# A change to a kernel

A Trainium2 kernel in raw Bass. Each change is traced through the code before it is run; then its result is given, and at the end why.

## The inputs

From the reference program:

~~~python
D_MODEL = 1024
BATCH = 1
SEQ = 1024
DEPTH = 1
GRID_W = 64
CTX_LEN = 256
N_HEADS = 8
N_KV_HEADS = 2
HEAD_DIM = 64
GROUP = N_HEADS // N_KV_HEADS
ATTN_W = N_HEADS * HEAD_DIM
KV_W = N_KV_HEADS * HEAD_DIM
WINDOW = 128
BLOCK = 128
HYENA_W = D_MODEL // 2
HYENA_ORDER = 2
FILTER_BANDS = 16
FILTER_EMB = 1 + 2 * FILTER_BANDS
FILTER_HIDDEN = 64
DECAY_TARGET = 1e-2
FAST_DECAY_PCT = 0.3
SLOW_DECAY_PCT = 1.5
ROPE_BASE = 10000.0
AXIS_ROT = HEAD_DIM // 2
N_EXPERTS = 16
EC_CAPACITY = 2
D_FF = 2048
N_BRANCHES = 2
EPS = 1e-6
NEG = -1e30
OFF_Q = 3 * HYENA_W
OFF_K = OFF_Q + ATTN_W
OFF_V = OFF_K + KV_W
OFF_G = OFF_V + KV_W
IN_W = OFF_G + N_BRANCHES * D_MODEL
kernel_name = 'hybrid_hyena_swa_ec_dit_layer'
~~~

The reference program's inputs, by name, type and shape:

~~~text
x: float32 [1, 1024, 1024]
c: float32 [1, 1024]
ctx: float32 [1, 256, 1024]
c_ctx: float32 [1024]
ada_w: float32 [1, 1024, 6144]
ada_b: float32 [1, 6144]
norm1: float32 [1, 1024]
norm2: float32 [1, 1024]
w_in: float32 [1, 1024, 4352]
conv_w: float32 [1, 3, 1536]
conv_b: float32 [1, 1536]
filt_w1: float32 [1, 33, 64]
filt_b1: float32 [1, 64]
filt_w2: float32 [1, 64, 64]
filt_b2: float32 [1, 64]
filt_w3: float32 [1, 64, 64]
filt_b3: float32 [1, 64]
filt_freq: float32 [1, 64]
filt_out: float32 [1, 64, 2048]
hyena_bias: float32 [1, 2, 512]
q_norm: float32 [1, 64]
k_norm: float32 [1, 64]
attn_sink: float32 [1, 8]
w_branch_a: float32 [1, 512, 1024]
w_branch_b: float32 [1, 512, 1024]
w_out: float32 [1, 1024, 1024]
router: float32 [1, 1024, 16]
w_gate: float32 [1, 16, 1024, 2048]
w_up: float32 [1, 16, 1024, 2048]
w_down: float32 [1, 16, 2048, 1024]
~~~

## The kernel

This version passes the check below. Parts that the changes do not touch are left out, as marked.

~~~python
from contextlib import ExitStack
import numpy as np
import concourse.bass as bass
from concourse import mybir
P = 128
D = 1024
L = 1024
LC = 256
KD = D // P
NT = L // P
NTC = LC // P
NTA = NT + NTC
LA = L + LC
HY = 512
NCH = HY // P
HC = HY // 2
# ... lines 17 to 25 left out
NE = 16
CAP = 2 * L // NE
AFF = 32 + NE
FF = 2048
BANDS = 16
EMB = 1 + 2 * BANDS
FH = 64
# ... lines 33 to 39 left out
GRID_W = 64
NG = NH + NKV
# ... lines 42 to 47 left out
U32 = mybir.dt.uint32
# ... lines 49 to 54 left out
G_UNITS = 2 * D // UW
UNITS = QKV_UNITS + HY_UNITS + G_UNITS
FH2 = FF // D
HU = 4
# ... lines 59 to 64 stand in the diff
def unit_column(u):
    if u < QKV_UNITS:
# ... lines 67 to 70 left out
def shape_constants():
# ... lines 72 to 76 left out
    lo, hi = np.log(1e-2) / 1.5, np.log(1e-2) / 0.3
# ... lines 78 to 80 left out
    row = np.repeat(np.arange(L // GRID_W, dtype=f), GRID_W)
    col = np.tile(np.arange(GRID_W, dtype=f), L // GRID_W)
    inv = (f(10000.0) ** (-np.arange(0, ROT, 2, dtype=f) / f(ROT))).astype(f)
    ang = np.concatenate([row[:, None] * inv, col[:, None] * inv], axis=-1).astype(f)
    fq = np.pi * (2 * np.arange(LQ)[None, :] + 1) / (2 * L)
    angles = [fq * (4 * np.arange(LQ)[:, None] + q) for q in range(4)]
    dft = np.stack([m for a in angles for m in (np.cos(a), np.sin(a))])
# ... lines 88 to 98 stand in the diff
        "rope_sin": np.sin(ang).astype(f),
        "dft": by_partition(np.concatenate([dft, -dft[6:8]])),
        "idft": by_partition(dft.transpose(0, 2, 1)),
    }
def build(nc, A, out):
    root = ExitStack()
    with root:
        taken = []
        def sem(name):
            taken.append(nc.alloc_semaphore(name=name))
            return taken[-1]
# ... lines 110 to 113 left out
        def scope(stack):
            def sb(name, shape, dt=F32):
                return stack.enter_context(nc.sbuf_tensor(name, shape, dt))
            def ps(name, shape, dt=F32):
                return stack.enter_context(nc.psum_tensor(name, shape, dt))
            return sb, ps
        g = {"nc": nc, "sem": sem, "scope": scope, "A": A, "out": out}
        sb, _ = scope(root)
# ... lines 122 to 126 left out
        g["ident"] = sb("ident", [P, P])
# ... lines 128 to 134 left out
        right, filters = ExitStack(), ExitStack()
        g["hid"] = right.enter_context(nc.sbuf_tensor("hid", [H2, L // 2], F32, side="right"))
        with ExitStack() as s12:
# ... lines 138 to 140 left out
            with ExitStack() as s:
# ... lines 142 to 166 left out
                g["tf"] = right.enter_context(nc.sbuf_tensor("dft_in", [P, 10, FC, LQ], F32, side="right"))
# ... lines 168 to 173 left out
        with ExitStack() as s:
# ... lines 175 to 183 left out
            with ExitStack() as below:
                sbw, _ = scope(below)
# ... lines 186 to 191 stand in the diff
            with ExitStack() as below:
                g["mT_hi"], g["mT_lo"] = (below.enter_context(nc.sbuf_tensor(n, [P, KD, L], F32R, side="right"))
# ... lines 194 to 199 stand in the diff
            g["idx"] = sbe("idx", [P, NE], U32)
            g["gate"] = sbe("gate", [P, NE])
            experts(g)
def three(pe, out, a_hi, a_lo, b_hi, b_lo, start, stop):
    pe.matmul(out, a_hi, b_hi, start=start, stop=False)
    pe.matmul(out, a_hi, b_lo, start=False, stop=False)
    return pe.matmul(out, a_lo, b_hi, start=False, stop=stop)
def front(g):
    nc, sem, A = g["nc"], g["sem"], g["A"]
    ident, ones, cols1, cols2, mod = g["ident"], g["ones"], g["cols1"], g["cols2"], g["mod"]
# ... lines 210 to 218 left out
    first, last = {}, {}
    for i, (u, _, _) in enumerate(groups):
        first.setdefault(u, i)
        last[u] = i + 1
# ... lines 223 to 227 left out
    with ExitStack() as s:
        sb, ps = g["scope"](s)
# ... lines 230 to 233 left out
        ssq, root, rstd = (sb(n, [P, NTA, NG]) for n in ("ssq", "q_root", "rstd"))
# ... lines 235 to 238 left out
        with ExitStack() as below:
            sbb, _ = g["scope"](below)
# ... lines 241 to 282 left out
        x_t, h_f, h_f_act, hi_ready, lo_ready = sem("x_t"), sem("h_f"), sem("h_f_act"), sem("h_hi_ready"), sem("h_lo_ready")
# ... lines 284 to 292 left out
        turned, part_hi, part_lo = sem("turned_early"), sem("turned_hi"), sem("turned_lo")
# ... lines 294 to 304 left out
        KEY_TILES = ((NT, NT + 1, 0, 1), (2, 3, 4, 5), (6, 7))
# ... lines 306 to 420 left out
                def high_part(u):
                    act.wait_ge(w_in[u % 2], 16 * (u // 2 + 1))
                    if u >= 2:
                        act.wait_ge(group_done, last[u - 2])
                    act.activation(w_hi[u % 2][:], w[:, u % 2], ACT.Copy).then_inc(w_hi_ready, 1)
# ... lines 426 to 597 left out
                def low_part(i):
                    h, k = GROUPS[i]
                    a, n = tokens(h)
                    dve.wait_ge(hi_ready, i + 1)
                    dve.tensor_tensor(h_lo[:, k, a:a + n], hf[:, i % 3, :n], h_hi[:, k, a:a + n].bitcast(F32),
                                      ALU.subtract).then_inc(lo_ready, 1)
# ... lines 604 to 887 left out
def inverse_root(dve, act_root, step, at, v, root, r, tmp, roots=1):
# ... lines 889 to 900 left out
    nc, sem, A = g["nc"], g["sem"], g["A"]
    ident, qkv = g["ident"], g["qkv"]
# ... lines 903 to 905 left out
        sb, ps = g["scope"](s)
# ... lines 907 to 921 left out
        p_q, p_w, p_c, p_o = (ps(n, [P, 512]) for n in ("p_turned", "p_window", "p_context", "p_o"))
# ... lines 923 to 933 left out
        def first_column(n):
            return 512 - P * len(blocks(n))
# ... lines 936 to 1093 left out
                def fill(count):
                    for _ in range(count):
                        pe.matmul(p_c[:], ident[:], qkv[:, 0, 0:512], start=True, stop=True)
# ... lines 1097 to 1197 left out
def class_sum(pe, out, table, x, c, first=True, last=True):
    for h in range(FC):
        mm = pe.matmul(out, table[:, h, P * c:P * c + P], x[:, h], start=first and h == 0, stop=last and h == FC - 1)
    return mm
def spectra(g, KS, ti):
    nc, sem, A = g["nc"], g["sem"], g["A"]
# ... lines 1204 to 1206 left out
        sb, ps = g["scope"](s)
# ... lines 1208 to 1211 left out
        pj = ps("p_k", [P, 4, 2, 512])
# ... lines 1213 to 1347 left out
def convolve(g, KS, ti):
    nc, sem, A = g["nc"], g["sem"], g["A"]
    ident, ya, tf = g["ident"], g["ya"], g["tf"]
    SETS = 2 * ORD
    N = SETS * FC
    with ExitStack() as s:
        sb, ps = g["scope"](s)
# ... lines 1355 to 1359 left out
        gate = sb("gate_in", [P, 2, L])
# ... lines 1361 to 1363 left out
        pj = ps("p_j", [P, 2, 512])
        p_b = ps("p_branch", [P, 2, 512])
# ... lines 1366 to 1371 left out
        step, spec_ready = sem("wave_step"), sem("spec_ready")
# ... lines 1373 to 1378 left out
        with nc.Block() as block:
# ... lines 1380 to 1537 left out
            def _(dve):
# ... lines 1539 to 1584 left out
                def gating(i):
# ... lines 1586 to 1588 left out
                    for j in range(2):
                        dve.tensor_tensor(ya[:, 2 * s_ + j, :].rearrange("p (n q) -> p n q", q=4),
                                          acc[:, j].rearrange("p q n -> p n q"),
                                          gate[:, j].rearrange("p (n q) -> p n q", q=4), ALU.mult).then_inc(gated, 1)
# ... lines 1593 to 1598 left out
def merge(g):
    nc, sem, A = g["nc"], g["sem"], g["A"]
    ident, mod, A2, ring = g["ident"], g["mod"], g["A2"], g["ring"]
# ... lines 1602 to 1607 left out
    with ExitStack() as s:
        sb, ps = g["scope"](s)
# ... lines 1610 to 1612 left out
        x_new = sb("x_new", [P, XB, D])
        second = slice(512, L)
        ya_lo = [g["ya_r"][:, c, second] for c in range(NCH)]
# ... lines 1616 to 1625 stand in the diff
        ss, rt, rs, tmp = (sb(n, [P, NT]) for n in ("ss2", "rt2", "rs2", "tmp2"))
        parts = sb("ss2_parts", [P, 2, NT])
        router = sb("router_w", [P, KD, NE])
        scaled, shift = sb("router_scaled", [P, KD, NE]), sb("router_shift", [P, NE])
# ... lines 1630 to 1635 stand in the diff
        mb_in = [sem(f"mb_in{i}") for i in range(2)]
        xr_in = [sem(f"xr_in{i}") for i in range(XB)]
# ... lines 1638 to 1643 left out
        v_step, rt_ready, xn_ready = sem("v2_step"), sem("rt2_ready"), sem("xn2_ready")
        h_ready = sem("h2_ready")
# ... lines 1646 to 1652 stand in the diff
        NO = KD
        jobs = [("m", i) for i in range(M)]
# ... lines 1655 to 1663 left out
        def half(n):
            return slice(512 * n, 512 * n + 512)
# ... lines 1666 to 1671 stand in the diff
                for i in range(M):
                    if i >= 2:
# ... lines 1674 to 1677 left out
                    if h == 0:
                        sp.dma_start(mb[:, i % 2], g["mb_dram"][P * j:P * j + P, :]).then_inc(mb_in[i % 2], 16)
# ... lines 1680 to 1685 stand in the diff
                        sp.wait_ge(x_stored[t % XB], 16 * (t // XB))
                        sp.wait_ge(xn_ready, t - XB + 1)
                        sp.wait_ge(job, n_job[("h", t - XB)])
                    sp.dma_start(x_new[:, t % XB], A["x"][0, P * t:P * t + P, :]).then_inc(xr_in[t % XB], 16)
# ... lines 1690 to 1702 left out
            def _(pe):
                def project(t, n):
# ... lines 1705 to 1710 left out
                    for k in range(KD):
                        if t == 0 and n == 0 and k in (0, 6, 7):
                            pe.wait_ge(wo_low, max(k + 1, 6))
                        at = slice(P * t, P * t + P)
# ... lines 1715 to 1718 left out
                for kind, t in jobs:
# ... lines 1720 to 1755 left out
                    else:
# ... lines 1757 to 1764 left out
                        for k in range(KD):
                            if k % 4 == 0:
                                pe.wait_ge(h_ready, 2 * t + k // 4 + 1)
                            mm = pe.matmul(logit_bank(t), h2[:, t % 2, k, :], scaled[:, k, :],
# ... lines 1769 to 1777 stand in the diff
                    act.activation(wo_hi[:, k, half(n)], wo[:, k, half(n)], ACT.Copy).then_inc(wo_high, 1)
                act.wait_ge(g["merge_in"], 48)
                for y, y_hi in ((ya, ya_hi), (yb, yb_hi)):
                    for c in range(NCH):
                        act.activation(y_hi[c], y[:, c, second], ACT.Copy).then_inc(y_high, 1)
                for i in range(M):
                    h, j = divmod(i, KD)
                    if i < KD:
                        for w, w_hi in ((wa, wa_hi), (wb, wb_hi)):
                            act.activation(w_hi[i], w[:, :, P * i:P * i + P], ACT.Copy).then_inc(w_high, 1)
# ... lines 1788 to 1796 left out
                    act.activation(mT_hi[:, j, half(h)], ta[:, i % 2], ACT.Copy).then_inc(mt_hi, 1)
                for k in range(NO):
                    out_high(k, 1)
                def square(t, n):
# ... lines 1801 to 1803 left out
                    act.activation(junk[:, half(n)], x_new[:, t % XB, half(n)], ACT.Square,
                                   accum_out=parts[:, n, t:t + 1]).then_inc(sq_ready, 1)
                def root(t):
                    act.wait_ge(v_step, 7 * t + 2)
                    act.activation(rt[:, t:t + 1], ss[:, t:t + 1], ACT.Sqrt).then_inc(rt_ready, 1)
                def turned(t, n):
# ... lines 1810 to 1831 left out
                root(NT - 1)
                turned(NT - 1, 1)
# ... lines 1834 to 1843 stand in the diff
                    column = slice(P * j, P * j + P)
                    pool.wait_ge(w_high, n + 1)
# ... lines 1846 to 1850 left out
            def _(dve):
                def out_low(k, n):
                    dve.wait_ge(wo_high, NO * n + k + 1)
                    dve.tensor_tensor(wo_lo[:, k, half(n)], wo[:, k, half(n)], wo_hi[:, k, half(n)].bitcast(F32),
                                      ALU.subtract).then_inc(wo_low, 1)
                def gated(i):
# ... lines 1857 to 1866 left out
                    second = mb[:, i % 2] if i < KD else b[:, 1]
# ... lines 1868 to 1907 left out
                def normed_rows(t):
                    dve.wait_ge(xnew_ready, 2 * t + 2)
                    if t >= 2:
                        dve.wait_ge(xn_stored[t % 2], 16 * (t // 2))
                    dve.tensor_scalar(xn[:, t % 2, :], x_new[:, t % XB, :], rs[:, t:t + 1], None, ALU.mult)\
                       .then_inc(xn_ready, 1)
# ... lines 1914 to 1933 left out
                dve.wait_ge(lg_ready, NT)
                dve.tensor_reduce(mxl[:], lg[:], AX, ALU.max).then_inc(sm_step, 1)
# ... lines 1936 to 1941 stand in the diff
                dve.reciprocal(sm[:], sm[:]).then_inc(sm_step, 1)
                dve.wait_ge(sm_step, 4)
                dve.wait_ge(aff_zero, 1)
                for h in range(2):
                    tiles = slice(h * NT // 2, (h + 1) * NT // 2)
# ... lines 1947 to 1955 stand in the diff
        w = g["A"]["w_gate"] if q < HU else g["A"]["w_up"]
        rows, columns = slice(256 * (q % HU), 256 * (q % HU) + 256), slice(D * c, D * c + D)
    else:
        j = i - GU
        w, rows, columns = g["A"]["w_down"], slice(256 * j, 256 * j + 256), slice(0, D)
    src = w[0][bass.ds(e, 1), rows, columns].rearrange("e (k p) n -> p (e k) n", p=P)
    sp.dma_start(g["ring"][:, i % RAW].rearrange("p (k n) -> p k n", k=2), src).then_inc(g["raw_in"][i % RAW], 16)
def experts(g):
    nc, sem, A = g["nc"], g["sem"], g["A"]
    aff = g["affT"]
    ident, A2, mod, g2row = g["ident"], g["A2"], g["mod"], g["g2row"]
# ... lines 1967 to 1999 stand in the diff
        pool_passed = sem("pool_passed")
        def each_expert(eng, body, first=True, last=True):
# ... lines 2002 to 2005 left out
        with nc.Block() as block:
            @block.sync
            def _(sp):
                def body(e, first, last):
# ... lines 2010 to 2017 stand in the diff
            def _(pool):
                pool.memset(mirror[:], 0.0).then_inc(mirror_zero, 1)
                pool.wait_ge(mirror_zero, 1)
                pool.affine_select(out=mirror[:], in_=mirror[:], compare_op=ALU.not_equal, fill=1.0, base=1 - P,
                                   pattern=[[1, P]], channel_multiplier=1).then_inc(mirror_ready, 1)
                def gather(e):
                    pool.wait_ge(idx_ready, e + 1)
                    pool.sem_inc(pool_passed, 1)
                    pool.indirect_dma_start(out=xe[:], out_offset=None, in_=g["xn2_dram"][:, :],
                                            in_offset=bass.IndirectOffsetOnAxis(ap=idx_e[:, 0:1], axis=0))\
                        .then_inc(gathered, 16)
# ... lines 2029 to 2034 left out
                def body(e, first, last):
# ... lines 2036 to 2039 left out
                    pool.wait_ge(yo_ready, e + 1)
# ... lines 2041 to 2044 left out
                    pool.wait_ge(yo_ready, e + 2)
# ... lines 2046 to 2050 left out
                pool.wait_ge(added, 16 * NE + 16)
            @block.scalar
            def _(act):
                def high_part(e, i, before=None):
                    act.wait_ge(raw_in[i % RAW], 16 * (EU // RAW * e + i // RAW + 1))
                    if not before:
                        act.wait_ge(unit_done, EU * e + i - PARTS + 1)
                    act.activation(r_hi[:, i % PARTS], ring[:, i % RAW], ACT.Copy).then_inc(hi_ready, 1)
                def turn_x(e, q, n, bank):
                    act.wait_ge(turn, n + 1)
                    for k in range(4):
                        ins = act.activation(xf[:, q, k, :], p_t[:, bank, P * k:P * k + P], ACT.Identity,
                                             bias=mod[:, 24 + 4 * q + k, 0:1], scale=A2[:, 4 * q + k:4 * q + k + 1])
                    ins.then_inc(turn_f, 1)
                    act.wait_ge(turn_f, 2 * e + q + 1)
# ... lines 2066 to 2073 stand in the diff
                            if not (first and c == 0):
                                act.wait_ge(turn, turns(e, 1) if c else turns(e, 3) - TURNS)
                            act.activation(au[:], p_a[:], ACT.Silu).then_inc(silu_ready, 1)
                        if i in TURN_AT:
                            q = TURN_AT[i]
                            if q >= 4:
                                if not last:
                                    turn_x(e + 1, q - 4, turns(e, q) - 1, q % 2)
                                continue
# ... lines 2083 to 2124 stand in the diff
                        if i in TURN_AT:
                            q = TURN_AT[i]
                            n = turns(e, q)
                            if q >= 4:
# ... lines 2129 to 2138 stand in the diff
                                half = slice(512 * h, 512 * h + 512) if last else h
                                dve.wait_ge(unit_done, EU * e + EU - 1 + h if last else EU * e + EU)
# ... lines 2141 to 2177 stand in the diff
                def turn_x(e, q, n, bank):
                    if q == 0:
                        pe.wait_ge(gathered, 16 * (e + 1))
                    if not (isinstance(n, int) and n < 2):
                        pe.wait_ge(turn_lo, n - 1)
                    for k in range(4):
                        mm = pe.transpose(p_t[:, bank, P * k:P * k + P], xe[:, P * (4 * q + k):P * (4 * q + k) + P],
                                          ident[:])
                    mm.then_inc(turn, 1)
                def turn_a(e, q, n):
                    pe.wait_ge(au_ready, FH2 * e + q // 2 + 1)
                    pe.wait_ge(turn_lo, n - 1)
                    for k in range(4):
                        mm = pe.transpose(p_t[:, q % 2, P * k:P * k + P], au[:, q % 2, P * k:P * k + P], ident[:])
# ... lines 2192 to 2204 stand in the diff
                                pe.wait_ge(au_ready, FH2 * e + c)
                            for k in range(2):
# ... lines 2207 to 2214 stand in the diff
                                pe.wait_ge(turn_lo, turns(e, (i - GU) // 2))
                                pe.wait_ge(lo_ready, EU * e + EU)
                            for k in range(4):
                                kk, slot = FF // P - 4 + k, (EU - 2 + k // 2) % PARTS
                                at = slice(D * (k % 2) + 512 * h, D * (k % 2) + 512 * h + 512)
                                mm = three(pe, p_y[:, 512 * h:512 * h + 512], a_hi[:, kk, :], a_lo[:, kk, :],
# ... lines 2221 to 2228 stand in the diff
                                kk = 2 * j + k
                                for h in range(2):
                                    at = slice(D * k + 512 * h, D * k + 512 * h + 512)
# ... lines 2232 to 2237 stand in the diff
                            if q < 4:
# ... lines 2239 to 2261 stand in the diff
def turns(e, q):
    return TURNS * e + q + 3
# ... lines 2264 to 2266 left out
def kernel(**inputs):
# ... lines 2268 to 2272 left out
    A = {n[3:]: nc.dram_tensor(n, a.shape, mybir.dt.from_np(a.dtype), kind="ExternalInput").ap()
# ... lines 2274 to 2278 left out
~~~

## The check

Each version is built for the chip and then run in the instruction-level simulator with its race detector on. The run must end, and the outputs must be finite and agree with the reference within bounds. A version can fail by a data race, a semaphore race, a deadlock, NaN or inf, wrong values, a read of memory that it has not written, or a refusal by the build. The simulator fills memory that was never written with NaN and refuses most reads of bytes that still belong to an earlier tile.

## Change 1, to the kernel above

~~~diff
--- before.py
+++ after.py
@@ -59,6 +59,7 @@
 GU = 2 * HU * FH2
 EU = GU + FF // 256
 RAW, PARTS = 12, 4
+NATIVE = 12
 AHEAD = 3
 TURNS = 6
 TURN_AT = {8: 0, 9: 1, 16: 2, 17: 3, 19: 4, 20: 5}
@@ -88,11 +89,16 @@
     def by_partition(m):
         return np.ascontiguousarray(m.reshape(len(m), LQ // P, P, LQ).transpose(2, 0, 1, 3).reshape(P, -1)).astype(f)
     sel = np.zeros((NH, GRP, P), f)
+    numbers = np.zeros((P, 2 * P + 2 * NT), f)
+    numbers[:, :P] = np.arange(P)[None, :]
+    numbers[:, P:2 * P] = np.arange(P)[None, :] >= np.arange(P)[:, None]
+    numbers[:, 2 * P::2] = P * np.arange(NT)[None, :] + np.arange(P)[:, None]
     for j in range(GRP):
         for kv in range(NKV):
             sel[NKV * j + kv, j, HD * kv:HD * kv + HD] = 1.0
     return {
         "sel": sel.reshape(NH, -1),
+        "numbers": numbers,
         "feat": np.ascontiguousarray(feat[order].T),
         "decay": np.ascontiguousarray((decay[order] / f(L)).reshape(NT, P, HY).transpose(1, 0, 2).reshape(P, -1)),
         "rope_cos": np.cos(ang).astype(f),
@@ -186,6 +192,10 @@
                 g["yb"], g["wa"], g["wb"] = (sbw(n, [P, NCH, D]) for n in ("yb_in", "w_a", "w_b"))
             hyena(g, right, filters)
             with ExitStack() as below:
+                g["first_index"] = below.enter_context(nc.sbuf_tensor("first_index", [P, 1], U32, side="right"))
+            pad = root.enter_context(nc.sbuf_tensor("right_pad", [P, 104], F32, side="right"))
+            g["first_gate"] = pad[:, 0:1]
+            with ExitStack() as below:
                 g["late_r"] = below.enter_context(nc.sbuf_tensor("late_parts", [P, 2, L // 2], F32R, side="right"))
             g["late"] = root.enter_context(nc.sbuf_tensor("late", [P, L], F32, side="right"))
             g["affT"] = g["late"][0:AFF, 0:L // 2]
@@ -194,6 +204,7 @@
                                           for n in ("mT_hi", "mT_lo"))
             g["ring"] = root.enter_context(nc.sbuf_tensor("ring", [P, RAW, 2048], F32, side="right"))
             g["raw_in"] = [sem(f"raw_in{i}") for i in range(RAW)]
+            g["idx_ready"] = sem("idx_ready")
             merge(g)
         with ExitStack() as s:
             sbe, _ = scope(s)
@@ -1616,10 +1627,14 @@
         yb_lo = [g["yb_r"][:, c, second] for c in range(NCH)]
         ya_hi = [x_parts[:, c] for c in range(NCH)]
         yb_hi = [g["late_r"][:, 0], g["late_r"][:, 1], g["yb_r"][:, 2, 0:512], g["yb_r"][:, 3, 0:512]]
+        with ExitStack() as below:
+            step_half = g["scope"](below)[0]("step_half", [P, 2, D], BF16)
         step = sb("m_step", [P, D])
         mb = step[:].rearrange("p (b n) -> p b n", b=2)
         xn = sb("x_normed", [P, 2, D])
         gates = xn[:].rearrange("p b (v n) -> p b v n", v=2)
+        with ExitStack() as below:
+            above = g["scope"](below)[0]("above", [P, 4 * KD * P], BF16)
         h2 = sb("h2", [P, 2, KD, P])
         ta, tb = (h2[:, i].rearrange("p k n -> p (k n)").rearrange("p (b n) -> p b n", b=2) for i in range(2))
         junk = g["late"]
@@ -1630,6 +1645,12 @@
         lg, ex = sb("lg", [P, NT, NE]), sb("ex", [P, NT, NE])
         aff = sb("aff", [P, NT // 2, AFF])
         mxl, sm = sb("mxl", [P, NT]), sb("sml", [P, NT])
+        numbers = sb("numbers_in", [P, 2 * P + 2 * NT])
+        slots, later = numbers[:, 0:P], numbers[:, P:2 * P]
+        pairs = numbers[:, 2 * P:].rearrange("p (t v) -> p t v", v=2)
+        counts = sb("counts", [P, 3, NT])
+        minus = sb("minus", [P, 2], BF16)
+        chosen = step[:].rearrange("p (t n) -> p t n", n=P)
         pj = ps("p_m", [P, 4, 2, 512])
         o_in, r_in = sem("wo_in"), sem("router_in")
         gates_in = [sem(f"gates_in{i}") for i in range(2)]
@@ -1646,7 +1667,10 @@
         scaled_ready, shift_ready, lg_ready = sem("router_scaled"), sem("router_shift"), sem("lg_ready")
         sm_step, exp_done = sem("sm_step"), sem("ex_ready")
         aff_zero = sem("aff_zero")
-        aff_t = sem("aff_t")
+        aff_t, aff_copied = sem("aff_t"), sem("aff_copied")
+        numbers_in, minus_ready, row_spread = sem("numbers_in"), sem("minus_ready"), sem("row_spread")
+        above_ready, counted, below_counted = sem("above_ready"), sem("counted"), sem("below_counted")
+        pairs_ready, chosen_ready, picked = sem("pairs_ready"), sem("chosen_ready"), sem("picked")
         x_stored = g["x_stored"] = [sem(f"x_stored{i}") for i in range(XB)]
         xn_stored = g["xn_stored"] = [sem(f"xn_stored{i}") for i in range(2)]
         M = 2 * KD
@@ -1666,6 +1690,16 @@
         shift_bank = pj[:, 3, 1, NT * NE:NT * NE + NE]
         def logit_bank(t):
             return pj[:, 3, t % 2, NE * t:NE * t + NE]
+        row = pj[:, 0].rearrange("p a n -> p (a n)")
+        below_bank, pick_bank = pj[:, 1, 0, 0:NT - 1], pj[:, 1, 1, 0:2]
+        def first_column(t):
+            at = 32 * (t // (NT // 2))
+            return aff[:, t % (NT // 2), at:at + 1]
+        def above_tile(t):
+            if t == NT - 1:
+                return step_half[:, 1]
+            at = P * (t * (t + 1) // 2)
+            return above[:, at:at + P * (t + 1)]
         with nc.Block() as block:
             @block.sync
             def _(sp):
@@ -1680,6 +1714,7 @@
                     if i == 1:
                         sp.dma_start(wo, A["w_out"][0].rearrange("(c p) n -> p c n", p=P)).then_inc(o_in, 16)
                         sp.dma_start(router[:], A["router"][0].rearrange("(c p) n -> p c n", p=P)).then_inc(r_in, 16)
+                        sp.dma_start(numbers[:], A["numbers"]).then_inc(numbers_in, 16)
                 sp.wait_ge(job, M)
                 for t in range(NT):
                     if t >= XB:
@@ -1769,9 +1804,24 @@
                                            start=k == 0, stop=k == KD - 1)
                     mm.then_inc(job, 1)
                 pe.wait_ge(sm_step, 6)
+                for t in range(NT):
+                    pe.transpose(row[:, P * t:P * t + P], first_column(t).broadcast_to([P, P]), ident[:])\
+                      .then_inc(row_spread, 1)
                 for t in range(NT // 2):
                     mm = pe.transpose(pj[0:AFF, 2, 0, P * t:P * t + P], aff[:, t, :], ident[:])
                 mm.then_inc(aff_t, 1)
+                pe.wait_ge(minus_ready, 1)
+                for t in range(1, NT):
+                    pe.wait_ge(above_ready, t + 1)
+                    for n in range(t):
+                        mm = pe.matmul(below_bank[:, n:n + 1], above_tile(t)[:, P * n:P * n + P], minus[:, 0:1],
+                                       start=t == 1 and n == 0, stop=t == NT - 1 and n == t - 1)
+                mm.then_inc(below_counted, 1)
+                pe.wait_ge(pairs_ready, 2)
+                for t in range(NT):
+                    pe.wait_ge(chosen_ready, t + 1)
+                    mm = pe.matmul(pick_bank, chosen[:, t], pairs[:, t], start=t == 0, stop=t == NT - 1)
+                mm.then_inc(picked, 1)
             @block.scalar
             def _(act):
                 def out_high(k, n):
@@ -1834,10 +1884,14 @@
                 act.wait_ge(sm_step, 2)
                 act.activation(ex[:], lg[:], ACT.Exp).then_inc(exp_done, 1)
                 store(NT - 1)
+                act.wait_ge(aff_t, 1)
+                act.activation(g["affT"], pj[0:AFF, 2, 0], ACT.Copy).then_inc(aff_copied, 1)
+                act.wait_ge(aff_copied, 1)
                 act.wait_ge(xn_stored[0], 16 * (NT // 2))
             @block.gpsimd
             def _(pool):
                 pool.memset(aff[:], 0.0).then_inc(aff_zero, 1)
+                pool.memset(minus[:], -1.0).then_inc(minus_ready, 1)
                 for n in range(2 * KD):
                     j, br = divmod(n, 2)
                     w, w_hi, w_lo = ((wa, wa_hi, wa_lo), (wb, wb_hi, wb_lo))[br]
@@ -1936,6 +1990,7 @@
                 dve.wait_ge(sm_step, 1)
                 dve.tensor_tensor(lg[:], lg[:], mxl[:].unsqueeze(2).broadcast_to([P, NT, NE]), ALU.subtract)\
                    .then_inc(sm_step, 1)
+                normed_rows(NT - 1)
                 dve.wait_ge(exp_done, 1)
                 dve.tensor_reduce(sm[:], ex[:], AX, ALU.add).then_inc(sm_step, 1)
                 dve.wait_ge(sm_step, 3)
@@ -1947,9 +2002,31 @@
                     dve.tensor_tensor(aff[:, :, 32 * h:32 * h + NE], ex[:, tiles],
                                       sm[:, tiles].unsqueeze(2).broadcast_to([P, NT // 2, NE]), ALU.mult)\
                        .then_inc(sm_step, 1)
-                normed_rows(NT - 1)
-                dve.wait_ge(aff_t, 1)
-                dve.tensor_copy(g["affT"], pj[0:AFF, 2, 0])
+                dve.wait_ge(sm_step, 6)
+                dve.wait_ge(numbers_in, 16)
+                for h in range(2):
+                    tiles = slice(h * NT // 2, (h + 1) * NT // 2)
+                    dve.tensor_copy(pairs[:, tiles, 1:2], aff[:, :, 32 * h:32 * h + 1]).then_inc(pairs_ready, 1)
+                for t in range(NT):
+                    dve.wait_ge(row_spread, 4 * (t // 4) + 4)
+                    dve.tensor_scalar(above_tile(t), row[:, 0:P * (t + 1)], first_column(t), 0.0, ALU.is_ge, ALU.add,
+                                      accum_out=counts[:, 0, t:t + 1]).then_inc(above_ready, 1)
+                    dve.scalar_tensor_tensor(out=step_half[:, 0, P * t:P * t + P], in0=row[:, P * t:P * t + P], scalar=first_column(t),
+                                             in1=later, op0=ALU.is_equal, op1=ALU.mult,
+                                             accum_out=counts[:, 1, t:t + 1]).then_inc(counted, 1)
+                dve.wait_ge(above_ready, NT)
+                dve.wait_ge(counted, NT)
+                dve.tensor_tensor(counts[:, 2], counts[:, 0], counts[:, 1], ALU.subtract).then_inc(counted, 1)
+                dve.wait_ge(below_counted, 1)
+                dve.wait_ge(counted, NT + 1)
+                dve.tensor_tensor(counts[:, 2, 0:NT - 1], counts[:, 2, 0:NT - 1], below_bank, ALU.add).then_inc(counted, 1)
+                dve.wait_ge(counted, NT + 2)
+                for t in range(NT):
+                    dve.tensor_scalar(chosen[:, t], slots, counts[:, 2, t:t + 1], float(P * (NT - 1 - t)),
+                                      ALU.subtract, ALU.is_equal).then_inc(chosen_ready, 1)
+                dve.wait_ge(picked, 1)
+                dve.tensor_copy(g["first_index"][:], pick_bank[:, 0:1]).then_inc(g["idx_ready"], 1)
+                dve.tensor_copy(g["first_gate"], pick_bank[:, 1:2])
 def load_unit(sp, g, e, i):
     if i < GU:
         c, q = divmod(i, 2 * HU)
@@ -1967,33 +2044,34 @@
     idx, gate, ring, raw_in = g["idx"], g["gate"], g["ring"], g["raw_in"]
     with ExitStack() as s:
         sb, ps = g["scope"](s)
-        r_hi, r_lo = sb("r_hi", [P, PARTS, 2048], F32R), sb("r_lo", [P, PARTS, 2048], F32R)
-        xf = sb("xf", [P, 2, 4, P])
-        x_hi, x_lo = sb("x_hi", [P, KD, P], F32R), sb("x_lo", [P, KD, P], F32R)
-        au = sb("au", [P, 2, 512])
+        r_hi = sb("r_hi", [P, PARTS, 2048], F32R)
         with ExitStack() as below:
             sbb, _ = g["scope"](below)
-            sbb("last_rows", [P, D])
+            sbb("r_lo_before", [P, PARTS - 1, 2048])
             vals, rows = sbb("vals", [AFF, CAP]), sbb("idx_rows", [AFF, CAP], U32)
             idx_f = sbb("idx_f", [AFF, CAP])
             mirror = sbb("mirror", [P, P])
             lists = sbb("lists", [P, 2, AFF])
             later, apart = sbb("later", [P, NE]), sbb("apart", [P, NE])
+        r_lo = sb("r_lo", [P, PARTS, 2048], F32R)
+        xf = sb("xf", [P, 2, 4, P])
+        x_hi, x_lo = sb("x_hi", [P, KD, P], F32R), sb("x_lo", [P, KD, P], F32R)
+        au = sb("au", [P, 2, 512])
         a_hi, a_lo = sb("a_hi", [P, FF // P, P], F32R), sb("a_lo", [P, FF // P, P], F32R)
         xe, yo = g["g1row"], g["late"]
-        idx_e = sb("idx_e", [P, 1], U32)
+        idx_e = g["first_index"]
         idx_s = sb("idx_s", [P, 2], U32)
         gate_e = sb("gate_e", [P, 1])
         p_a = ps("p_a", [P, 2, 512])
         p_b = ps("p_b", [P, 2, 512])
         p_y = ps("p_y2", [P, D])
         p_t = ps("p_t2", [P, 2, 512])
-        p_c = p_t
+        p_c = p_y[:].rearrange("p (b n) -> p b n", b=2)
         best, found, gone = sem("best"), sem("found"), sem("gone")
         as_float, turned, kept = sem("as_float"), sem("turned"), sem("kept")
         mirror_zero, mirror_ready, lists_ready, mirrored = sem("mirror_zero"), sem("mirror_ready"), sem("lists"), sem("mirrored")
         hi_ready, lo_ready, unit_done = sem("hi_ready"), sem("lo_ready"), sem("unit_done")
-        idx_ready, gathered, gate_ready = sem("idx_ready"), sem("gathered"), sem("gate_ready")
+        idx_ready, gathered, gate_ready = g["idx_ready"], sem("gathered"), sem("gate_ready")
         turn, turn_f, turn_hi, turn_lo = sem("turn"), sem("turn_f"), sem("turn_hi"), sem("turn_lo")
         silu_ready, au_ready = sem("silu_ready"), sem("au_ready")
         yo_ready, added = sem("yo_ready"), sem("added")
@@ -2010,8 +2088,10 @@
                     for i in range(EU):
                         if first and i < 4:
                             continue
-                        if not (first and i < RAW):
-                            sp.wait_ge(lo_ready, EU * e + i - RAW + 1)
+                        if first and i >= RAW:
+                            sp.wait_ge(unit_done, i - RAW + 1)
+                        if not first:
+                            sp.wait_ge(lo_ready, EU * e + i - RAW + 1 - NATIVE)
                         load_unit(sp, g, e, i)
                 each_expert(sp, body)
             @block.gpsimd
@@ -2066,8 +2146,8 @@
                     act.activation(x_hi[:, 4 * q:4 * q + 4, :], xf[:, q], ACT.Copy).then_inc(turn_hi, 1)
                 def body(e, first, last):
                     for i in range(EU):
-                        if not (last and i + AHEAD >= EU):
-                            high_part(e, i + AHEAD, first and i + AHEAD < PARTS)
+                        if not (last and i + AHEAD >= EU or first and i + AHEAD < NATIVE):
+                            high_part(e, i + AHEAD, first and i + AHEAD < NATIVE + PARTS)
                         if i < GU and i % (2 * HU) == HU:
                             c = i // (2 * HU)
                             act.wait_ge(unit_done, EU * e + i)
@@ -2083,42 +2163,46 @@
                             act.wait_ge(turn, turns(e, q))
                             act.activation(a_hi[:, 4 * q:4 * q + 4, :].rearrange("p k m -> p (k m)"), p_t[:, q % 2],
                                            ACT.Copy).then_inc(turn_hi, 1)
-                for i in range(AHEAD):
-                    high_part(0, i, True)
                 for q in range(2):
                     turn_x(0, q, q, q)
                 each_expert(act, body)
             @block.vector
             def _(dve):
                 def low_part(e, i):
-                    dve.wait_ge(hi_ready, EU * e + i + 1)
+                    dve.wait_ge(hi_ready, EU * e + i + 1 - NATIVE)
                     dve.tensor_tensor(r_lo[:, i % PARTS], ring[:, i % RAW], r_hi[:, i % PARTS].bitcast(F32),
                                       ALU.subtract).then_inc(lo_ready, 1)
-                def take_index(e, first):
-                    if not first:
-                        dve.wait_ge(gathered, 16 * e)
+                def take_index(e):
+                    dve.wait_ge(gathered, 16 * e)
                     dve.tensor_copy(idx_e[:, 0:1], idx[:, bass.ds(e, 1)]).then_inc(idx_ready, 1)
                 def turn_x(q, n):
                     dve.wait_ge(turn_hi, n + 1)
                     dve.tensor_tensor(x_lo[:, 4 * q:4 * q + 4, :], xf[:, q], x_hi[:, 4 * q:4 * q + 4, :].bitcast(F32),
                                       ALU.subtract).then_inc(turn_lo, 1)
+                def product_of_halves(e, c, i):
+                    dve.wait_ge(silu_ready, FH2 * e + c + 1)
+                    dve.wait_ge(unit_done, EU * e + i + 1)
+                    dve.tensor_tensor(au[:], au[:], p_b[:], ALU.mult).then_inc(au_ready, 1)
+                def activations_low(e, q):
+                    dve.wait_ge(turn_hi, turns(e, q))
+                    dve.tensor_tensor(a_lo[:, 4 * q:4 * q + 4, :].rearrange("p k m -> p (k m)"), p_t[:, q % 2],
+                                      a_hi[:, 4 * q:4 * q + 4, :].rearrange("p k m -> p (k m)").bitcast(F32),
+                                      ALU.subtract).then_inc(turn_lo, 1)
                 def body(e, first, last):
-                    for i in range(EU):
+                    for i in range(NATIVE if first else 0, EU):
                         if i < GU and i % (2 * HU) == 2 * HU - 1:
-                            c = i // (2 * HU)
-                            dve.wait_ge(silu_ready, FH2 * e + c + 1)
-                            dve.wait_ge(unit_done, EU * e + i + 1)
-                            dve.tensor_tensor(au[:], au[:], p_b[:], ALU.mult).then_inc(au_ready, 1)
+                            product_of_halves(e, i // (2 * HU), i)
                         if not (last and i + AHEAD >= EU):
                             low_part(e, i + AHEAD)
                         if i == 0 and not last:
-                            take_index(e + 1, False)
+                            take_index(e + 1)
                         if i == EU // 2:
                             if not first:
                                 dve.wait_ge(yo_ready, e)
                                 dve.wait_ge(added, 16 * e)
-                            dve.tensor_copy(gate_e[:, 0:1], gate[:, bass.ds(e, 1)]).then_inc(gate_ready, 1)
-                            if not last:
+                            dve.tensor_copy(gate_e[:, 0:1], g["first_gate"] if first else gate[:, bass.ds(e, 1)])\
+                               .then_inc(gate_ready, 1)
+                            if not (first or last):
                                 dve.tensor_copy(idx_s[:, 0:1], idx[:, bass.ds(e, 1)])
                             for h in range(2 if last else 0):
                                 dve.tensor_scalar(idx_s[:, h:h + 1], idx[:, bass.ds(e, 1)], 2, h, ALU.mult, ALU.add)
@@ -2129,10 +2213,7 @@
                                 if not last:
                                     turn_x(q - 4, n - 1)
                                 continue
-                            dve.wait_ge(turn_hi, n)
-                            dve.tensor_tensor(a_lo[:, 4 * q:4 * q + 4, :].rearrange("p k m -> p (k m)"), p_t[:, q % 2],
-                                              a_hi[:, 4 * q:4 * q + 4, :].rearrange("p k m -> p (k m)").bitcast(F32),
-                                              ALU.subtract).then_inc(turn_lo, 1)
+                            activations_low(e, q)
                         if i == EU - 1:
                             dve.wait_ge(gate_ready, e + 1)
                             for h in range(2) if last else (slice(0, D),):
@@ -2141,37 +2222,54 @@
                                 dve.scalar_tensor_tensor(out=yo[:, half], in0=p_y[:, half], scalar=gate_e[:, 0:1],
                                                          in1=g2row[:, half], op0=ALU.mult, op1=ALU.mult)\
                                    .then_inc(yo_ready, 1)
-                for r in range(CAP // 8):
-                    at = slice(8 * r, 8 * r + 8)
-                    if r:
-                        dve.wait_ge(gone, r)
-                    dve.max(vals[:, at], aff).then_inc(best, 1)
-                    dve.wait_ge(best, r + 1)
-                    dve.max_index(rows[:, at], vals[:, at], aff).then_inc(found, 1)
-                    dve.wait_ge(found, r + 1)
-                    if r < CAP // 8 - 1:
-                        dve.match_replace(aff, vals[:, at], aff, -1.0).then_inc(gone, 1)
-                dve.tensor_copy(idx_f[:], rows[:]).then_inc(as_float, 1)
-                dve.wait_ge(turned, 1)
-                dve.tensor_copy(lists[:], p_c[:, 0].rearrange("p (v n) -> p v n", v=2)[:, :, 0:AFF]).then_inc(lists_ready, 1)
-                dve.wait_ge(mirrored, 1)
-                first = [lists[:, v, 0:NE] for v in range(2)]
-                second = [p_c[:, 1, NE * v:NE * v + NE] for v in range(2)]
-                dve.tensor_tensor(later[:], second[0], first[0], ALU.is_gt).then_inc(kept, 1)
-                dve.scalar_tensor_tensor(out=apart[:], in0=second[1], scalar=float(L // 2), in1=first[1],
-                                         op0=ALU.add, op1=ALU.subtract).then_inc(kept, 1)
-                dve.wait_ge(kept, 2)
-                dve.tensor_tensor(apart[:], apart[:], later[:], ALU.mult).then_inc(kept, 1)
-                dve.wait_ge(kept, 3)
-                dve.tensor_tensor(g["idx"][:], first[1], apart[:], ALU.add).then_inc(kept, 1)
-                dve.tensor_tensor(g["gate"][:], second[0], first[0], ALU.max).then_inc(kept, 1)
-                dve.wait_ge(kept, 5)
-                take_index(0, True)
-                dve.wait_ge(gathered, 16)
-                for i in range(AHEAD):
-                    low_part(0, i)
-                    if i < 2:
-                        turn_x(i, i)
+                def choose(a, b):
+                    for r in range(a, b):
+                        at = slice(8 * r, 8 * r + 8)
+                        if r:
+                            dve.wait_ge(gone, r)
+                        dve.max(vals[:, at], aff).then_inc(best, 1)
+                        dve.wait_ge(best, r + 1)
+                        dve.max_index(rows[:, at], vals[:, at], aff).then_inc(found, 1)
+                        dve.wait_ge(found, r + 1)
+                        if r < CAP // 8 - 1:
+                            dve.match_replace(aff, vals[:, at], aff, -1.0).then_inc(gone, 1)
+                def copy_lists():
+                    dve.wait_ge(turned, 1)
+                    dve.tensor_copy(lists[:], p_c[:, 0].rearrange("p (v n) -> p v n", v=2)[:, :, 0:AFF])\
+                       .then_inc(lists_ready, 1)
+                def merge_lists():
+                    dve.wait_ge(mirrored, 1)
+                    first = [lists[:, v, 0:NE] for v in range(2)]
+                    second = [p_c[:, 1, NE * v:NE * v + NE] for v in range(2)]
+                    dve.tensor_tensor(later[:], second[0], first[0], ALU.is_gt).then_inc(kept, 1)
+                    dve.scalar_tensor_tensor(out=apart[:], in0=second[1], scalar=float(L // 2), in1=first[1],
+                                             op0=ALU.add, op1=ALU.subtract).then_inc(kept, 1)
+                    dve.wait_ge(kept, 2)
+                    dve.tensor_tensor(apart[:], apart[:], later[:], ALU.mult).then_inc(kept, 1)
+                    dve.wait_ge(kept, 3)
+                    dve.tensor_tensor(g["idx"][:], first[1], apart[:], ALU.add).then_inc(kept, 1)
+                    dve.tensor_tensor(g["gate"][:], second[0], first[0], ALU.max).then_inc(kept, 1)
+                    dve.wait_ge(kept, 5)
+                def first_half_of_first():
+                    for i in range(2 * HU - 1, NATIVE):
+                        if i == 2 * HU - 1:
+                            product_of_halves(0, 0, i)
+                            choose(CAP // 8 - 2, CAP // 8)
+                            dve.tensor_copy(idx_f[:], rows[:]).then_inc(as_float, 1)
+                        if i + AHEAD >= NATIVE:
+                            low_part(0, i + AHEAD)
+                        if i == NATIVE - 2:
+                            copy_lists()
+                        if i in TURN_AT:
+                            activations_low(0, TURN_AT[i])
+                    merge_lists()
+                    take_index(1)
+                dve.tensor_copy(idx_s[:, 0:1], idx_e[:, 0:1])
+                choose(0, 4)
+                for q in range(2):
+                    turn_x(q, q)
+                choose(4, CAP // 8 - 2)
+                first_half_of_first()
                 each_expert(dve, body)
             @block.tensor
             def _(pe):
@@ -2192,13 +2290,22 @@
                     mm.then_inc(turn, 1)
                 def body(e, first, last):
                     for i in range(EU):
-                        pe.wait_ge(lo_ready, EU * e + i + 1)
-                        hi, lo = r_hi[:, i % PARTS], r_lo[:, i % PARTS]
+                        native = first and i < NATIVE
+                        if native:
+                            pe.wait_ge(raw_in[i], 16)
+                        else:
+                            pe.wait_ge(lo_ready, EU * e + i + 1 - NATIVE)
+                        hi, lo, whole = r_hi[:, i % PARTS], r_lo[:, i % PARTS], ring[:, i % RAW]
                         if i < GU:
                             c, q = divmod(i, 2 * HU)
                             out = p_a if q < HU else p_b
                             if i in (0, HU // 2):
-                                pe.wait_ge(turn_lo, turns_before(e) - (i == 0))
+                                if first:
+                                    pe.wait_ge(turn_f, 1 + (i > 0))
+                                else:
+                                    pe.wait_ge(turn_lo, turns_before(e) - (i == 0))
+                            if first and i == NATIVE:
+                                pe.wait_ge(turn_lo, turns_before(e))
                             if q == 0 and not (first and c == 0):
                                 pe.wait_ge(silu_ready, FH2 * e + c)
                             if q == HU and not (first and c == 0):
@@ -2207,8 +2314,12 @@
                                 kk = 2 * (q % HU) + k
                                 for h in range(2):
                                     at = slice(D * k + 512 * h, D * k + 512 * h + 512)
-                                    mm = three(pe, out[:, h], x_hi[:, kk, :], x_lo[:, kk, :], hi[:, at], lo[:, at],
-                                               kk == 0, kk == KD - 1)
+                                    if native:
+                                        mm = pe.matmul(out[:, h], xf[:, kk // 4, kk % 4, :], whole[:, at],
+                                                       start=kk == 0, stop=kk == KD - 1)
+                                    else:
+                                        mm = three(pe, out[:, h], x_hi[:, kk, :], x_lo[:, kk, :], hi[:, at], lo[:, at],
+                                                   kk == 0, kk == KD - 1)
                         elif last and i >= EU - 2:
                             h = i - EU + 2
                             if h == 0:
@@ -2221,8 +2332,11 @@
                                            r_hi[:, slot, at], r_lo[:, slot, at], False, kk == FF // P - 1)
                         else:
                             j = i - GU
-                            if j == 0 and not first:
-                                pe.wait_ge(yo_ready, e)
+                            if j == 0:
+                                if first:
+                                    pe.wait_ge(idx_ready, 2)
+                                else:
+                                    pe.wait_ge(yo_ready, e)
                             if j % 2 == 0:
                                 pe.wait_ge(turn_lo, turns(e, j // 2))
                             for k in range(2):
@@ -2232,6 +2346,10 @@
                                     mm = three(pe, p_y[:, 512 * h:512 * h + 512], a_hi[:, kk, :], a_lo[:, kk, :],
                                                hi[:, at], lo[:, at], kk == 0, kk == FF // P - 1)
                         mm.then_inc(unit_done, 1)
+                        if first and i == NATIVE - 2:
+                            turn_lists()
+                        if first and i == NATIVE - 1:
+                            mirror_lists()
                         if i in TURN_AT:
                             q = TURN_AT[i]
                             n = turns(e, q) - 1
@@ -2239,23 +2357,23 @@
                                 turn_a(e, q, n)
                             elif not last:
                                 turn_x(e + 1, q - 4, n, q % 2)
+                def turn_lists():
+                    pe.wait_ge(as_float, 1)
+                    pe.transpose(p_c[:, 0, 0:AFF], vals[:], ident[0:AFF, 0:AFF])
+                    pe.transpose(p_c[:, 0, 256:256 + AFF], idx_f[:], ident[0:AFF, 0:AFF]).then_inc(turned, 1)
+                def mirror_lists():
+                    pe.wait_ge(mirror_ready, 1)
+                    pe.wait_ge(lists_ready, 1)
+                    pe.matmul(p_c[:, 1, 0:2 * NE].rearrange("p (v n) -> p v n", v=2), mirror[:], lists[:, :, 32:AFF],
+                              start=True, stop=True).then_inc(mirrored, 1)
                 def fill(count):
                     for _ in range(count):
-                        pe.matmul(p_y[:, 0:512], r_hi[:, 0, 0:P], r_hi[:, 0, 512:1024], start=True, stop=True)
-                pe.wait_ge(hi_ready, 1)
-                pe.wait_ge(found, CAP // 8 - 1)
-                fill(5)
-                pe.wait_ge(as_float, 1)
-                pe.transpose(p_c[:, 0, 0:AFF], vals[:], ident[0:AFF, 0:AFF])
-                pe.transpose(p_c[:, 0, 256:256 + AFF], idx_f[:], ident[0:AFF, 0:AFF]).then_inc(turned, 1)
-                pe.wait_ge(mirror_ready, 1)
-                pe.wait_ge(lists_ready, 1)
-                pe.matmul(p_c[:, 1, 0:2 * NE].rearrange("p (v n) -> p v n", v=2), mirror[:], lists[:, :, 32:AFF],
-                          start=True, stop=True).then_inc(mirrored, 1)
-                fill(13)
+                        pe.matmul(p_y[:, 0:512], ident[:], ring[:, 0, 0:512], start=True, stop=True)
+                pe.wait_ge(raw_in[0], 16)
+                fill(8)
                 for q in range(2):
                     turn_x(0, q, q, q)
-                fill(7)
+                fill(2)
                 each_expert(pe, body)
 def turns_before(e):
     return TURNS * e + 2
~~~

### Trace

1. The diff, in order:
   - Constants: `NATIVE = 12`. A `numbers` input [128, 272].
   - Setup: `first_index` (U32, right side, scope closed), then `right_pad` [P,104] over the same end, with `first_gate = pad[:, 0:1]`. `idx_ready` moves to setup.
   - `merge` buffers: `step_half` under `step`, `above` under `h2`, plus `numbers`, `counts`, `minus`; `chosen` views `step`. PSUM views: `row` (pj[:,0], two banks), `below_bank` (pj[:,1,0]), `pick_bank` (pj[:,1,1]).
   - `merge` engines: SP loads `numbers`. PE adds row transposes, counting and picking matmuls. ACT copies `affT`. Pool sets `minus`. DVE ranks expert 0's tokens and writes `first_index` and `first_gate`; `normed_rows(NT-1)` moves earlier.
   - `experts` buffers: list scratch moves under slot 3 of `r_lo`; `p_c` moves from `p_t` to `p_y`; `idx_e` is `first_index`.
   - `experts` engines: units 0..11 of expert 0 run in fp32 straight from `ring` and `xf`. Waits on `hi_ready` and `lo_ready` drop by 12. The top-k and list merge are interleaved into expert 0.

2. Ranking arithmetic. `above_tile(t)` holds row[j] >= a[i] for j in tiles 0..t, and `counts[:,0]` sums it. `counts[:,1]` sums equal values with n >= p, itself included. The difference is the number of tokens in earlier tiles with value >= a, plus own-tile tokens that are greater or equal-and-earlier. PE adds minus the sum over later tiles, and `float(P * (NT - 1 - t))` supplies 128 per later tile. For t = 7 the constant is 0 and `counts[:, 2, 0:NT - 1]` rightly leaves it alone. The rank is correct, ties included.

3. Sizes and aliases in `merge`. Tiles 0..6 use 128·28 = 3584 bf16 columns of 4096; `above` is 8192 bytes, as is `h2`. Tile 7 uses `step_half[:, 1]`, 1024 columns. Does `chosen` overwrite tile 7 too soon? `dve.wait_ge(below_counted, 1)` comes first, after PE's last read. The scratch half is covered by `counted` >= NT. `h2` is last read by the logit matmuls, which precede `lg_ready`. These close.

4. PSUM in `merge`. For t < 4 DVE waits `row_spread` 4, so bank 0 is finished; for t >= 4 it waits 8. PE then writes pj[:,2,0] and pj[:,1,*], other banks. In `below_bank` only t = 1, n = 0 has start. The Trainium skill (PSUM) states that a matmul without `first_mm` adds where the bit is set and overwrites where clear, so column n = 1 at t = 2 overwrites and later ones add. All the operands are 0/1 and -1 in bf16, which are exact.

5. `first_index` against `right_pad`. The pad spans 416 bytes from the right end; `first_index` lies at the end and `first_gate` at the pad's low end. They do not meet, and nothing else printed writes the pad. `first_index` is written before `idx_ready` 1, on which `gather(0)` waits.

6. Scratch under `r_lo`. `r_lo_before` takes 3·8192 bytes, and the lists need 3·512 + 512 + 384 + 128 = 2560 bytes, inside slot 3. The first writer of slot 3 is `low_part(0, 15)`, in `body` at i = 12, after `merge_lists`. Units 12, 13, 14 go to slots 0, 1, 2. That closes.

7. Ring and parts, expert 0. SP for i = 12 waits `unit_done` 1, for i = 23 waits 12; native units are read only by PE. For e = 1, i = 0 the wait is 24 + 0 - 12 + 1 - 12 = 1, the low part of unit 12, the previous tenant of slot 0. For i = 11 it is 12, which is unit 23. ACT starts at `high_part(0, 12)` at i = 9 and waits raw_in[0] >= 32. For unit 16 it waits `unit_done` 13, guarding slot 0. These agree.

8. Interleaving of expert 0. DVE i = 7 waits `silu_ready` 1 and `unit_done` 8, both reachable from native units. It gives `au_ready` 1 before `choose(14, 16)`, and PE's `turn_a` after unit 8 can run. After unit 10 PE waits `as_float`, given at DVE i = 7. DVE i = 10 waits `turned`. After unit 11 PE waits `lists_ready`, and DVE then waits `mirrored`. No cycle appears. The `fill` writes of `p_y` come earlier on PE. Unit 16's first write of `p_y` waits `idx_ready` 2, issued after `merge_lists`.

9. `xf` for native units: PE waits `turn_f` 1 at i = 0 and 2 at i = 2, where kk becomes 4. Units 0..11 form whole groups (`p_a`, `p_b`, `p_a`). Unit 12 starts `p_b` and waits `turn_lo` 2 before using `x_lo`. This closes.

10. Do all users of the shifted counters drop by 12? `lo_ready` is incremented only by `low_part`. Expert 0's `first_half_of_first` gives units 12, 13, 14. `body` then gives i + 3 from 15 upward, running into the next expert, and the last expert stops where i + AHEAD >= EU. EU = 16 + 8 = 24 and NE = 16, so units 12..383 are counted: 384 - 12 = 372 increments in all.
    - PE, ordinary wait: `EU * e + i + 1 - NATIVE`. At e = 15, i = 22 this is 371. Reachable.
    - DVE on `hi_ready`: shifted likewise.
    - SP: shifted.
    - PE, last expert's final pair: `pe.wait_ge(lo_ready, EU * e + EU)`, with e = 15: 360 + 24 = 384.

11. Was that last line changed? The hunk at old line 2207 has 8 lines and ends at 2214, `if h == 0:`. The next hunk starts at 2221. The wait lies between them, in the printed kernel, and stays `EU * e + EU`. Before the change 384 increments existed; now 372 do. Could another increment raise the counter? `merge` creates its own semaphores, and `experts` has `lo_ready = sem("lo_ready")` with `low_part` as its only printed incrementer. The other engines show no `then_inc(lo_ready` in the printed code. The count stays 12 short.

12. Effect. In expert 15 PE reaches i = 22, passes the wait for 371, enters `elif last and i >= EU - 2` with h = 0, and waits for 384 for ever. `unit_done` stops at 382. DVE waits in the last expert for `EU * e + EU - 1` = 383, so `yo_ready` is never given and Pool's final waits on `yo_ready` and `added` hang.

13. Weighing. The ranking, aliases, ring reuse and interleaving traced all close. The unshifted `lo_ready` wait is certain on every schedule. Forecast: the run stalls near the end of the last expert, after the other experts have run.

Verdict before the run: it deadlocks (chance of passing: 3 in 100).

### Result

The version deadlocked.

~~~text
DeadlockException: Deadlock detected!
simulate(): machine quiescent with 42 timeline(s) still parked — deadlock:
  core 0 I-10272: parked on SemWait { wait: SyncWait { sync_type: semaphore, id: 199, ant_name: Some("unit_done"), wait_mode: sem_ge_imm, wait_value: Some(383), wait_reg: None }, receive_overhead_ns: 7 }
  core 0 I-11324: parked on SemWait { wait: SyncWait { sync_type: semaphore, id: 198, ant_name: Some("lo_ready"), wait_mode: sem_ge_imm, wait_value: Some(384), wait_reg: None }, receive_overhead_ns: 29 }
~~~

## Trying a fix

Step 11 found it: `lo_ready` parked at 384 is PE's unshifted `pe.wait_ge(lo_ready, EU * e + EU)`, while only 372 increments exist. The `unit_done` wait for 383 is the DVE's, following from it. The repair subtracts `NATIVE` there; step 10's other waits are already shifted.

~~~diff
--- before.py
+++ after.py
@@ -2325,5 +2325,5 @@
                             if h == 0:
                                 pe.wait_ge(turn_lo, turns(e, (i - GU) // 2))
-                                pe.wait_ge(lo_ready, EU * e + EU)
+                                pe.wait_ge(lo_ready, EU * e + EU - NATIVE)
                             for k in range(4):
                                 kk, slot = FF // P - 4 + k, (EU - 2 + k // 2) % PARTS
~~~

At e = 15 the wait becomes 372, exactly the count after `low_part` of unit 383, so both last low parts are ready before PE reads them. DVE issues that part at i = 20, before its wait for `unit_done` 383, so no cycle is left. No buffer or increment changes. The remaining risk is wrong values or a race judged only at the end, in the ranking or in left-out lines; the first run got as far as the last expert. Chance of passing: 90 in 100.

The patched version passed the check.

The run confirms that the stall is gone and that no race, bad value or second deadlock stood behind it in the simulator; the patched version was not run on a chip. The patch cures the fault, adds no order beyond what the last expert's reads of both low parts need, and gives up nothing of the change. No other printed wait on `lo_ready` or `hi_ready` needs mending.

## Why change 1 failed

A wait for at least a count must not ask for more than all the increments on its semaphore. Before the change all 384 low parts were made, so the line could be met. The lowered wait still orders the reads of `r_lo` after their writes. A chip would hang too (not run): the Trainium skill's page on debugging hangs names unsatisfiable semaphore waits as a cause.

The trace in hindsight. The forecast was right, by the true cause. Step 10 decided it by its count of increments against the wait, and step 11 confirmed from the hunk bounds that the wait was unchanged.
Step 1 is false in "Waits on `hi_ready` and `lo_ready` drop by 12": the wait `EU * e + EU` did not drop; steps 10 and 11 put this right.
Step 3's "which precede `lg_ready`" leans on left-out lines, and step 11's sole incrementer rests on the printed code. The patched version keeps the ranking, aliases, ring reuse and interleaving, so its pass settles those doubts for the simulator only.

To carry over. When a change stops some loop trips from incrementing a semaphore, count the total increments left and compare every wait on that semaphore with it, including the special branch of the last iteration.
